# A change to a kernel

A Trainium2 kernel in Tile. Each change is traced through the code before it is run; then its result is given, and at the end why.

## The inputs

From the reference program:

~~~python
D_MODEL = 1024
BATCH = 1
SEQ = 256
DEPTH = 2
N_MIXERS = 4
HEADS_PER_GROUP = 4
GROUP_WIDTH = D_MODEL // N_MIXERS
HD = GROUP_WIDTH // HEADS_PER_GROUP
MIX_WIDTH = N_MIXERS * GROUP_WIDTH
NSA_HEADS = HEADS_PER_GROUP
NSA_CMP_LEN = 32
NSA_CMP_STRIDE = 16
NSA_CMP_HIDDEN = 4 * HD
NSA_SEL_LEN = 64
NSA_TOPK = 16
NSA_WINDOW = 512
DIFF_HEADS = HEADS_PER_GROUP
DIFF_QK_DIM = HD // 2
DIFF_V_DIM = HD
GLA_HEADS = HEADS_PER_GROUP
GLA_DK = HD // 2
GLA_DV = HD
GLA_GATE_RANK = 16
GLA_TAU = 16.0
HG_HEADS = HEADS_PER_GROUP
HG_DK = HD
HG_DV = HD
CHUNK = 64
Q_BLOCK = 128
D_FF = 7 * D_MODEL // 2
N_EXPERTS = 8
TOP_K = 2
D_FF_EXPERT = 7 * D_MODEL // 2
PLE_DIM = 256
EPS = 1e-6
NEG = -1e30
BIG = 1e30
IN_COLS = sum(IN_SPLITS)
kernel_name = 'hybrid_nsa_diff_gla_hgrn2_moe_block'
~~~

The reference program's inputs, by name, type and shape:

~~~text
x: float32 [1, 256, 1024]
p: float32 [2, 1, 256, 256]
norm_attn: float32 [2, 1024]
w_in: float32 [2, 1024, 3228]
w_out: float32 [2, 1024, 1024]
nsa_cmp_pos: float32 [2, 2, 32, 64]
nsa_cmp_w1: float32 [2, 2, 2048, 256]
nsa_cmp_w2: float32 [2, 2, 256, 64]
nsa_qk_gain: float32 [2, 4, 64]
diff_qk_gain: float32 [2, 2, 32]
diff_lambda: float32 [2, 4, 32]
diff_norm: float32 [2, 64]
gla_w_gate2: float32 [2, 16, 128]
gla_b_gate: float32 [2, 128]
gla_norm: float32 [2, 64]
hgrn_lb_logits: float32 [2, 256]
hgrn_norm: float32 [2, 64]
norm_ffn: float32 [2, 1024]
ffn_w_gate: float32 [1, 1024, 3584]
ffn_w_up: float32 [1, 1024, 3584]
ffn_w_down: float32 [1, 3584, 1024]
moe_router: float32 [1, 1024, 8]
moe_w_gate: float32 [1, 8, 1024, 3584]
moe_w_up: float32 [1, 8, 1024, 3584]
moe_w_down: float32 [1, 8, 3584, 1024]
ple_norm: float32 [2, 1024]
ple_w_gate: float32 [2, 1024, 1024]
ple_w_proj: float32 [2, 256, 1024]
~~~

## The kernel

This version passes the check below. Parts that the changes do not touch are left out, as marked.

~~~python
import math
from bisect import bisect
from contextlib import ExitStack, contextmanager
import numpy as np
import concourse.bass as bass
import concourse.tile as tile
from concourse import mybir
from concourse._compat import with_exitstack
F32 = mybir.dt.float32
F32R = mybir.dt.float32r
BF16 = mybir.dt.bfloat16
U8 = mybir.dt.uint8
I32 = mybir.dt.int32
U32 = mybir.dt.uint32
AF = mybir.ActivationFunctionType
ALU = mybir.AluOpType
AX = mybir.AxisListType
P = 128
D = 1024
NK = D // P
DEPTH = 2
EPS = 1e-6
NEG = -1e30
N_EXP = 8
NB = 7
RAW = 2048
PAR = {}
_o = 0
for _n, _w in (("lam", 128), ("dn", 64), ("gn", 64), ("rn", 64), ("lb", 512), ("cg", 6), ("pos", 32),
               ("w2", 256), ("wg2", 128), ("router", 64)):
    PAR[_n] = slice(_o, _o + _w)
    _o += _w
NPAR = _o
CF = {}
_o = 0
for _n, _w in (("ident", 128), ("esel", 3 * 10), ("rsel", 3 * 128), ("sel", 64), ("dup", 256), ("hm2", 2),
               ("hm4", 4), ("hm2m", 2), ("hm4m", 4), ("hm4s", 4), ("valid", 2), ("iota", 128), ("iota8", 8)):
    CF[_n] = slice(_o, _o + _w)
    _o += _w
NCF = _o
CB = {}
_o = 0
for _n, _w in (("ident", 128), ("causal", 128), ("cmp", 64), ("tri", 128), ("ones", 128), ("bd", 256)):
    CB[_n] = slice(_o, _o + _w)
    _o += _w
NCB = _o
QS = (((0, 1, 2, 3),), ((0, 1), (2, 3)))
W = (50.0, 58.0, 34.0, 18.0)
LEVELS = (256, 128, 64, 32, 16, 8, 4, 2)
@with_exitstack
def decoder_trunk(ctx: ExitStack, tc: tile.TileContext, A, out, stop=None, tap=None):
    nc = tc.nc
    sb = ctx.enter_context(tc.tile_pool(name="sb", bufs=1))
    ps = ctx.enter_context(tc.tile_pool(name="ps", bufs=1, space=bass.MemoryType.PSUM))
    dr = ctx.enter_context(tc.tile_pool(name="dr", bufs=1, space=bass.MemoryType.DRAM))
    BUFS = {"raw": 3, "hi": 2, "lo": 2, "x": 2, "g": 1, "par": 1, "sm": 24, "sm2": 4, "d": 2, "c": 4, "e": 2}
    MIXER = {"A2": (4, 2048), "S1": (4, 1024), "A1": (2, 1024), "k2": (3, 2048), "ll": (2, 3168), "q": (5, 4096),
             "k1": (3, 1024), "S8": (4, 8192), "at": (6, 1024), "F1": (1, 1024), "Vt": (1, 7168), "mix": (1, 8192)}
    FFN = ({"S1": (14, 1024), "hi+": (2, 8192), "lo+": (2, 8192), "raw+": (5, 8192), "S8": (2, 8192),
            "S2": (4, 2048)},
           {"hi+": (1, 8192), "lo+": (1, 8192), "S8": (2, 8192), "raw+": (8, 8192), "S1": (4, 1024),
            "S2": (6, 2048)})
    count = [0]
    turn = {}
    phase = {}
    @contextmanager
    def phase_pool(name, bufs):
        with tc.tile_pool(name=name, bufs=1, reuse_waits="tile") as pool:
            for tag, (n, size) in bufs.items():
                count[0] += 1
                pool.tile([P, size // 4], F32, name=f"{tag}_{count[0]}", tag=tag, bufs=n)
            phase.update(pool=pool, bufs={tag: n for tag, (n, _) in bufs.items()})
            turn.update(hi=-1, lo=-1)
            yield
            phase.clear()
    def T(tag, shape, dt=F32, keep=False):
        count[0] += 1
        name = f"{tag}_{count[0]}"
        if phase and tag + "+" in phase["bufs"] and not keep:
            n = BUFS[tag] + phase["bufs"][tag + "+"]
            turn[tag] = (turn.get(tag, -1) + 1) % n
            if turn[tag] >= BUFS[tag]:
                return phase["pool"].tile(shape, dt, name=name, tag=tag + "+", bufs=n - BUFS[tag])
        if tag in BUFS:
            return sb.tile(shape, dt, name=name, tag=tag, bufs=BUFS[tag])
        return phase["pool"].tile(shape, dt, name=name, tag=tag, bufs=phase["bufs"][tag])
    def PS(tag, shape, dt=F32):
        count[0] += 1
        return ps.tile(shape, dt, name=f"p{tag}_{count[0]}", tag="p" + tag, bufs=BUFS[tag])
    V, S, G, PE = nc.vector, nc.scalar, nc.gpsimd, nc.tensor
    def f(ap):
        return ap.bitcast(F32)
    def act_copy(o, i, scale=1.0):
        return S.activation(o, i, AF.Copy, scale=scale)
    plan = []
    def plan_layer(i):
# ... lines 97 to 102 left out
        plan.extend(A["w_out"][i, t] for t in range(4))
        ends.append(len(plan))
        plan.extend((A["p"][i], A["ple_proj"][i]))
        if i == 0:
# ... lines 107 to 110 left out
        else:
            gu = [(e, b) for e in range(N_EXP) for b in range(NB)]
            for n, (e, b) in enumerate(gu):
                plan.extend(A["moe_gu"][e, b, t] for t in range(4))
                if n:
                    e1, b1 = gu[n - 1]
                    plan.extend(A["moe_dn"][e1, 2 * b1 + t] for t in range(2))
            plan.extend(A["moe_dn"][N_EXP - 1, 2 * (NB - 1) + t] for t in range(2))
        plan.extend(A["ple_gate"][i, t] for t in range(4))
        ends.append(len(plan))
    ends = []
    for i in range(DEPTH):
        plan_layer(i)
    ring = []
    at = [0, 0]
    def load_next():
        if at[0] < len(plan):
            src = plan[at[0]]
            n = src.shape[1]
            t = T("raw", [P, RAW], keep=bisect(ends, at[0]) != bisect(ends, at[1]))
            nc.sync.dma_start(t[:, :n], src)
            ring.append(t[:, :n])
            at[0] += 1
    def pop():
        while at[0] < min(at[1] + BUFS["raw"] + phase["bufs"].get("raw+", 0) - 1, len(plan)) or at[0] <= at[1]:
            load_next()
        at[1] += 1
        return ring.pop(0)
    last = {}
    def split(x, o_hi, o_lo, note=True):
        a = act_copy(o_hi, x)
        b = V.tensor_tensor(o_lo, x, f(o_hi), op=ALU.subtract)
        if note:
            last.update(act=a, dve=b)
        return a, b
    ready = []
    fence = {}
    def ahead(n, parts=2):
        ready.extend([pop_split(parts) for _ in range(n)])
    def hold():
        fence.update(last)
    def after(ins, eng):
        if eng in fence:
            tc.add_manual_dep(ins.ins, fence[eng].ins.name,
                              mybir.DependencyInfo(mybir.DependencyClass.NoSync, mybir.DependencyReason.DATA),
                              reason="order")
    def pop_split(parts=2):
        if ready:
            return ready.pop(0)
        r = pop()
        n = r.shape[1]
        hi, lo = T("hi", [P, RAW], F32R)[:, :n], T("lo", [P, RAW], F32R)[:, :n]
        for c in range(0, n, n // parts):
            cs = slice(c, c + n // parts)
            a, b = split(r[:, cs], hi[:, cs], lo[:, cs], False)
            after(a, "act")
            after(b, "dve")
        return hi, lo
    def mm3(o, lh, ll, rh, rl, start, stop):
        PE.matmul(o, lh, rh, start=start, stop=False)
        PE.matmul(o, lh, rl, start=False, stop=False)
        PE.matmul(o, ll, rh, start=False, stop=stop)
    def mm(o, l, r, start=True, stop=True):
        PE.matmul(o, l, r, start=start, stop=stop, skip_group_check=True)
    h = sb.tile([P, 2, D], F32, name="h")
    cf = sb.tile([P, NCF], F32, name="cf")
    nc.sync.dma_start(h[:, 0, :], A["x"][0])
    nc.sync.dma_start(cf[:, :P], A["const_f"][:, :P])
    one = sb.tile([P, 1], F32, name="one")
    V.memset(one, 1.0)
    ident = cf[:, CF["ident"]]
    def transpose(o, i):
        PE.transpose(o, i, ident[:i.shape[0], :i.shape[0]])
    mhalf = sb.tile([P, 8], F32, name="mhalf")
    V.memset(mhalf, -0.5)
    def rstd(ss, n, w):
        r = T("sm", [P, w])
        V.tensor_scalar(r[:n], ss[:n], EPS, None, op0=ALU.add)
        G.tensor_tensor(r[:n], r[:n], mhalf[:n, :w], op=ALU.pow)
        return r
    def gain_row(name, i):
        g = T("g", [P, D])
        src = A[name]
        nc.scalar.dma_start(g, bass.AP(tensor=src.tensor, offset=src.offset + i * D, ap=[[0, P], [1, D]]))
        return g
    def norm(g, cn, x, t):
        ss = T("sm", [P, 2])
        for q in range(2):
            cols = slice(q * 512, (q + 1) * 512)
            S.activation(cn[:, t, cols], h[:, t, cols], AF.Square, scale=1.0 / 32.0, accum_out=ss[:, q:q + 1])
        rs = T("sm", [P, 1])
        V.scalar_tensor_tensor(rs, ss[:, 0:1], EPS, ss[:, 1:2], op0=ALU.add, op1=ALU.add)
        G.tensor_tensor(rs, rs, mhalf[:, :1], op=ALU.pow)
        for q in range(2):
            cols = slice(q * 512, (q + 1) * 512)
            V.scalar_tensor_tensor(cn[:, t, cols], h[:, t, cols], rs, g[:, cols], op0=ALU.mult, op1=ALU.mult)
            transposed(cn, t, q, *x)
    def two():
        return T("x", [P, NK, 256], F32R), T("x", [P, NK, 256], F32R)
    def transposed(x, t, q, xh, xl):
        pt = PS("e", [P, 4, P])
        for c in range(4):
            transpose(pt[:, c, :], x[:, t, (4 * q + c) * P:(4 * q + c + 1) * P])
        split(pt, xh[:, 4 * q:4 * q + 4, t * P:(t + 1) * P], xl[:, 4 * q:4 * q + 4, t * P:(t + 1) * P])
    g_next = gain_row("norm_attn", 0)
    nc.sync.dma_start(h[:, 1, :], A["x"][1])
    cb = sb.tile([P, NCB], BF16, name="cb")
    msk = sb.tile([P, 7, 64], U8, name="msk")
    tcat = sb.tile([P, 9 * P], F32R, name="tcat")
    identb = cb[:, CB["ident"]]
    def late_consts():
        nc.scalar.dma_start(cf[:, P:], A["const_f"][:, P:])
        nc.scalar.dma_start(cb, A["const_b"])
        tf = T("S8", [P, 9 * P + 7 * 64])
        nc.scalar.dma_start(tf, A["const_t"])
        V.tensor_copy(tcat, tf[:, :9 * P])
        V.tensor_copy(msk.rearrange("p a b -> p (a b)"), tf[:, 9 * P:])
    def product_part(acc, q, xh, xl, w=None, ts=(0, 1)):
        wh, wl = [v.rearrange("p (k n) -> p k n", k=2) for v in w or pop_split()]
        for t in ts:
            for kk in range(2):
                for n in range(2):
                    k = 2 * q + kk
                    mm3(acc[t][n], xh[:, k, t * P:(t + 1) * P], xl[:, k, t * P:(t + 1) * P],
                        wh[:, kk, n * 512:(n + 1) * 512], wl[:, kk, n * 512:(n + 1) * 512],
                        k == 0, k == NK - 1)
                yield 1.3
    def now(stream):
        while True:
            try:
                next(stream)
            except StopIteration as e:
                return e.value
    def weave(*streams):
        left = {n: [g, 0.0, total] for n, (g, total) in enumerate(streams)}
        values = [None] * len(streams)
        while left:
            for n in sorted(left, key=lambda n: left[n][1] / left[n][2]):
                try:
                    w = next(left[n][0])
                except StopIteration as e:
                    values[n] = e.value
                    del left[n]
                    break
                if w:
                    left[n][1] += w
                    break
            else:
                raise RuntimeError("the streams wait for each other")
        return values
    def mixers(i, g_attn):
        lam_init = 0.8 - 0.6 * math.exp(-0.3 * i)
        par = T("par", [P, NPAR])
        if i == 0:
            load_next()
            load_next()
        nc.scalar.dma_start(par, A["params"][i])
        if i == 0:
            late_consts()
        cg = par[:, PAR["cg"]]
        cn = T("S8", [P, 2, D])
        xh, xl = two()
        ahead(2)
        for t in range(2):
            norm(g_attn, cn, (xh, xl), t)
        Vt = T("Vt", [P, 2, 896])
        mix = T("mix", [P, 2, D])
        v_slc, v_win, d_v, g_v, r_i = 0, 64, 128, 384, 640
        dup = cf[:, CF["dup"]]
        def t_group():
            acc = [PS("d", [P, 424]) for _ in range(2)]
            for q in range(2):
                yield from t_part(acc, q, (0, 1))
            return acc
        def t_part(acc, q, ts, w=None):
            wh, wl = [v.rearrange("p (k n) -> p k n", k=4) for v in w or pop_split()]
            for kk in range(4):
                for t in ts:
                    k = 4 * q + kk
                    mm3(acc[t], xh[:, k, t * P:(t + 1) * P], xl[:, k, t * P:(t + 1) * P],
                        wh[:, kk, :], wl[:, kk, :], k == 0, k == NK - 1)
                yield 0.55 * len(ts)
        def c_pair():
            wh, wl = pop_split()
            wh = wh.rearrange("p (k n) -> p k n", k=NK)
            wl = wl.rearrange("p (k n) -> p k n", k=NK)
            o = PS("d", [P, 2, 256])
            for c in range(2):
                for k in range(NK):
                    mm3(o[:, c, :], wh[:, k, c * P:(c + 1) * P], wl[:, k, c * P:(c + 1) * P],
                        xh[:, k, :], xl[:, k, :], k == 0, k == NK - 1)
                    if k % 4 == 3:
                        yield 1.3
            return o
        gz = T("S8", [P, 2, 2, 396])
        z, ls = gz[:, 0], gz[:, 1]
        gl = T("sm2", [P, 2, 16])
        acc = [PS("d", [P, 424]) for _ in range(2)]
        w = [pop_split() for _ in range(2)]
        for t in range(2):
            for q in range(2):
                now(t_part(acc, q, (t,), w[q]))
            V.tensor_copy(gl[:, t, :], acc[t][:, 268:284])
            act_copy(z[:, t, :268], acc[t][:, :268])
# ... lines 315 to 321 left out
        pst = PS("c", [P, 2, 10])
        o = now(c_pair())
        sq = T("S1", [P, 256])
        S.activation(sq, o[:, 0, :], AF.Square)
# ... lines 326 to 329 left out
        act_copy(kv, o[:, 1, :])
        o = now(c_pair())
        sq = T("A2", [P, 2, 256])
        S.activation(sq, o, AF.Square)
# ... lines 334 to 363 left out
        def spread(dst, src, m, n):
            V.tensor_tensor(dst, src.unsqueeze(1).to_broadcast([P, n, 256]),
                            m.unsqueeze(2).to_broadcast([P, n, 256]), op=ALU.mult)
# ... lines 367 to 381 left out
        qn = T("q", [P, 4, 256])
        rn = now(queries(2, mgn, cf[:, CF["hm2m"]], 64.0 ** -0.5, [qn, qn]))
        pd = PS("e", [P, 2, 256])
        for j in range(2):
# ... lines 386 to 396 left out
        for j in range(2):
            for l in range(16):
                if l % 8 == 0:
                    w1 = pop().rearrange("p (l n) -> p l n", n=256)
                gq = 2 * j + l % 2
                PE.matmul(ph[32 * gq:32 * gq + 32, :], Xc[:, j, l, :], w1[:, l % 8, :],
                          start=l < 2, stop=l >= 14, skip_group_check=True)
        hs = T("S1", [P, 256])
        V.tensor_copy(hs, ph)
# ... lines 406 to 410 left out
        S.activation(sg, pht, AF.Exp, scale=-1.0)
# ... lines 412 to 434 left out
        S.activation(kcT, pkc, AF.Copy, scale=cg[:, 2:3])
# ... lines 436 to 446 left out
        S.activation(ls, ls, AF.Exp, scale=-1.0)
        S.activation(ls, ls, AF.Ln, bias=one)
# ... lines 449 to 453 left out
        if i > 0:
# ... lines 455 to 462 left out
            S.activation(ls[:, :, :256], zf, AF.Ln)
        lh, ll = T("ll", [P, 2, 396], F32R), T("ll", [P, 2, 396], F32R)
        split(ls, lh, ll)
        pk = PS("c", [P, 2, 256])
        for c in range(2):
# ... lines 468 to 471 left out
        def finish(m, t, po):
            osl = mix[:, t, m * 256:(m + 1) * 256].rearrange("p (h d) -> p h d", d=64)
            s2 = T("F1", [P, 4, 64])
            S.activation(s2, po, AF.Square, scale=0.125)
            ss = T("sm", [P, 4])
            V.tensor_reduce(ss, s2, axis=AX.X, op=ALU.add)
            rs = rstd(ss, P, 4)
            if m == 1:
                V.tensor_tensor(osl, po, ngain.unsqueeze(1).to_broadcast([P, 4, 64]), op=ALU.mult)
            else:
                V.tensor_tensor(osl, po, osl, op=ALU.mult)
            V.tensor_tensor(osl, osl, rs.unsqueeze(2).to_broadcast([P, 4, 64]), op=ALU.mult)
        ngain = T("sm2", [P, 64])
        S.mul(ngain, par[:, PAR["dn"]], 1.0 - lam_init)
        def scores(qs, heads, t, ka):
            o = PS("c", [P, len(heads), (t + 1) * P])
            for a, hd in enumerate(heads):
                mm(o[:, a, :], qs[:, hd, t * P:(t + 1) * P], ka[:, :(t + 1) * P], True, False)
                mm(o[:, a, t * P:], identb, cb[:, CB["causal"]], False, True)
            return o
        def softmax(o, sc):
            n = o.shape[1]
            mx = T("sm", [P, 4])[:, :n]
            V.tensor_reduce(mx, o, axis=AX.X, op=ALU.max)
            V.scalar_tensor_tensor(mx, mx, -1.0, sc, op0=ALU.mult, op1=ALU.mult)
            p = T("A2", [P, n, o.shape[2]])
            sm = T("sm", [P, 4])[:, :n]
            for a in range(n):
# ... lines 500 to 504 left out
        def turned(t, p, on_act):
            n = p.shape[1]
            pt = PS("c", [P, n, t + 1, P])
            for a in range(n):
                for kb in range(t + 1):
                    transpose(pt[:, a, kb, :], p[:, a, kb * P:(kb + 1) * P])
            s = T("A2", [P, n, t + 1, P])
            if on_act:
                act_copy(s, pt)
            else:
                V.tensor_copy(s, pt)
            return s
        def weighted(po, s, vof):
            for a in range(s.shape[1]):
                for kb in range(s.shape[2]):
                    mm(po[:, a, :], s[:, a, kb, :], vof(a, kb), kb == 0, kb == s.shape[2] - 1)
        def nsa_cmp(t):
            osl = mix[:, t, 0:256].rearrange("p (h d) -> p h d", d=64)
            pc = PS("c", [P, 4, 32])
            for a in range(4):
                mm(pc[:, a, :], qn[:, a, t * P:(t + 1) * P], kcT, True, False)
                mm(pc[:, a, :], identb, cb[:, CB["cmp"]][:, t * 32:(t + 1) * 32], False, True)
            p, r = softmax(pc, rn[:, t, :])
            V.tensor_tensor(r, r, nsg[:, t, :, 0], op=ALU.mult)
# ... lines 529 to 559 left out
        def differential(t, c, hs):
# ... lines 561 to 563 left out
            W = T("A1", [P, n, (t + 1) * P])
# ... lines 565 to 588 left out
        def halves(ap, B):
            return ap.rearrange("p (b s r) -> p b s r", s=2, r=B // 2)
        def decays(c):
            src = slice(268, 396) if c == 0 else slice((c - 1) * P, c * P)
            E = T("S8", [P, 8, 256])
            sc = 1.0 / 16.0 if c == 0 else 1.0
            for t in range(2):
                for n in range(2):
                    o = PS("e", [P, 4, P])
                    r = tcat[:, (t + 4 * n) * P:(t + 4 * n + 4) * P]
                    mm(o, lh[:, t, src], r, True, False)
                    mm(o, ll[:, t, src], r, False, True)
                    if t == 0:
                        S.activation(E[:, 4 * n:4 * n + 4, :P], o, AF.Exp, scale=sc)
# ... lines 603 to 607 left out
                    yield 0.5
            kk = kg[:, 0, :] if c == 0 else kr[:, c - 1, :]
            for n, B in enumerate(LEVELS):
                lo = halves(E[:, n, :], B)[:, :, 0, :]
                G.tensor_tensor(lo, lo, halves(kk, B)[:, :, 0, :], op=ALU.mult)
            return E
        def head_pair(E, q, d):
            Z = T("S8", [P, 2, 8, P])
            for n, B in enumerate(LEVELS):
                r = B // 2
                up = halves(E[:, n, :], B)[:, :, 1, :].unsqueeze(1).to_broadcast([P, 2, 256 // B, r])
# ... lines 619 to 622 left out
            for t in range(2):
                V.tensor_tensor(at_[t], ident.unsqueeze(1).to_broadcast([P, 2, P]),
                                d[:, t, :].unsqueeze(2).to_broadcast([P, 2, P]), op=ALU.mult)
                for ns in ((7, 6, 5, 4), (3, 2, 1)):
                    pl = PS("e", [P, len(ns), 2, 64])
                    for j, n in enumerate(ns):
                        mm(pl[:, j, :, :], E[:, n, t * P:(t + 1) * P], Z[:, :, n, t * 64:(t + 1) * 64])
                    for j, n in enumerate(ns):
                        B = LEVELS[n]
# ... lines 632 to 641 left out
        def linear_out(m, at4, vcol, ts=(0, 1)):
            for t in ts:
                po = PS("e", [P, 4, 64])
                for a in range(4):
                    at_ = at4[a // 2]
                    vs = slice(vcol + a * 64, vcol + a * 64 + 64)
                    if t:
                        mm(po[:, a, :], at_[2][:, a % 2, :], Vt[:, 0, vs], True, False)
                    mm(po[:, a, :], at_[t][:, a % 2, :], Vt[:, t, vs], t == 0, True)
                finish(m, t, po)
                yield 1.5
        done = set()
        dq = [T("q", [P, 4, 256]) for _ in range(2)]
        qg, qr = T("q", [P, 4, 256]), T("q", [P, 4, 256])
# ... lines 656 to 658 left out
        def dense():
            rd.append((yield from queries(4, mgd, cf[:, CF["hm4m"]], 32.0 ** -0.5, dq)))
            done.add("dq")
            o = yield from c_pair()
            V.tensor_copy(kg[:, 0, :], o[:, 0, :])
            spread(qg, o[:, 1, :], cf[:, CF["hm4s"]], 4)
            V.scalar_tensor_tensor(self_g, o[:, 1, :], 32.0 ** -0.5, kg[:, 0, :], op0=ALU.mult, op1=ALU.mult)
            done.add("g")
            o = yield from c_pair()
            for c in range(2):
# ... lines 669 to 678 left out
            V.tensor_copy(d0, pd0)
            done.add("r")
            acc = yield from t_group()
            for t in range(2):
                act_copy(Vt[:, t, 140:564], acc[t])
            done.add("T1")
            acc = yield from t_group()
            for t in range(2):
# ... lines 687 to 689 left out
            gain(2, "gn")
            done.add("T2")
            acc = yield from t_group()
            for t in range(2):
                act_copy(Vt[:, t, 732:], acc[t][:, :164])
                silu(mix[:, t, 768:], acc[t][:, 164:420])
            gain(3, "rn")
            done.add("dense")
        def silu(o, x):
            S.activation(o, x, AF.Exp, scale=-1.0)
            G.tensor_scalar(o, o, 1.0, None, op0=ALU.add)
            V.reciprocal(o, o)
            V.tensor_tensor(o, o, x, op=ALU.mult)
        def gain(m, nm):
            sl = mix[:, :, m * 256:(m + 1) * 256].rearrange("p t (h d) -> p t h d", d=64)
            G.tensor_tensor(sl, sl, par[:, PAR[nm]].unsqueeze(1).unsqueeze(1).to_broadcast([P, 2, 4, 64]),
                            op=ALU.mult)
        def softmaxes():
# ... lines 708 to 713 left out
            for n in range(len(units) + 2):
                if n < len(units):
                    u = units[n]
                    if u[0] is differential:
                        yield from need("dq")
                        yield from need("T1")
                    going.append(u[0](*u[1:]))
                for w in sorted(going[max(0, n - 2):n + 1], key=going.index, reverse=True):
                    yield next(w)
            done.add("softmaxes")
        def linear():
            yield from need("g")
            E = yield from decays(0)
# ... lines 727 to 729 left out
            E = yield from decays(1)
            yield from need("T2")
            yield from linear_out(2, (a0, a1), g_v)
            done.add("gla")
            a0 = yield from head_pair(E, qr[:, 0:2, :], d0[:, :, 4:6])
            E = yield from decays(2)
            a1 = yield from head_pair(E, qr[:, 2:4, :], d0[:, :, 6:8])
            return a0, a1
        def need(what):
            while what not in done:
                yield 0
        mh, ml, oacc = [], [], []
        def turn_part(q, t):
            pt = PS("d", [P, 2, P])
            for c in range(2):
                transpose(pt[:, c, :], mix[:, t, (2 * q + c) * P:(2 * q + c + 1) * P])
            ks, tk = slice(2 * q, 2 * q + 2), slice(t * P, (t + 1) * P)
            split(pt, mh[0][:, ks, tk], ml[0][:, ks, tk])
        def project(q):
            for t in range(2):
                turn_part(q, t)
            return product_part(oacc, q, mh[0], ml[0])
        def outputs():
            yield from need("softmaxes")
            yield from need("dense")
            mh.append(T("x", [P, NK, 256], F32R))
            ml.append(T("x", [P, NK, 256], F32R))
            oacc.extend([PS("c", [P, 512]) for _ in range(2)] for _ in range(2))
            yield from project(0)
            yield from project(1)
            yield from need("gla")
            yield from project(2)
        g_ffn = gain_row("norm_ffn", i)
        _, _, (a0, a1), _ = weave((dense(), W[0]), (softmaxes(), W[1]), (linear(), W[2]), (outputs(), W[3]))
        w = pop_split()
        for t in range(2):
            now(linear_out(3, (a0, a1), r_i, (t,)))
            turn_part(3, t)
            now(product_part(oacc, 3, mh[0], ml[0], w, (t,)))
        if tap:
            tap(i, "mix", mix)
        return par, g_ffn, oacc
    def layer(i, g_attn):
        with phase_pool(f"mixers{i}", MIXER):
            given = mixers(i, g_attn)
        with phase_pool(f"ffn{i}", FFN[i]):
            return feed_forward(i, *given)
    def feed_forward(i, par, g_ffn, acc):
        ahead((4, 3)[i], 4)
        pTh, pTl = [v.rearrange("p (k n) -> p k n", k=2) for v in pop_split()]
        wh, wl = pop_split()
        wh = wh.rearrange("p (k n) -> p k n", k=2)
        wl = wl.rearrange("p (k n) -> p k n", k=2)
        cn, pp = T("S8", [P, 2, D]), T("S8", [P, 2, D])
        xh, xl = two()
        for t in range(2):
            add_to_h(acc, t)
            norm(g_ffn, cn, (xh, xl), t)
            for n in range(2):
                o = PS("d", [P, 512])
                for k in range(2):
                    mm3(o, pTh[:, k, t * P:(t + 1) * P], pTl[:, k, t * P:(t + 1) * P],
                        wh[:, k, n * 512:(n + 1) * 512], wl[:, k, n * 512:(n + 1) * 512], k == 0, k == 1)
                act_copy(pp[:, t, n * 512:(n + 1) * 512], o)
        hold()
        if tap:
            tap(i, "h1", h)
        g_ple = gain_row("ple_norm", i)
        if i == 0:
            acc = ffn(xh, xl)
        else:
            acc = None
            moe(cn, xh, xl, par)
        cn = T("S8", [P, 2, D])
        xh, xl = two()
        ahead(2)
        for t in range(2):
            if acc:
                add_to_h(acc, t)
            norm(g_ple, cn, (xh, xl), t)
            if t == 0:
                hold()
        if tap:
            tap(i, "h2", h)
        g_attn = gain_row("norm_attn", i + 1) if i + 1 < DEPTH else None
        acc = [[PS("c", [P, 512]) for _ in range(2)] for _ in range(2)]
        for qs in QS[i]:
            w = [pop_split() for _ in qs]
            for t in range(2):
                for q, wq in zip(qs, w):
                    now(product_part(acc, q, xh, xl, wq, (t,)))
        for t in range(2):
            for n in range(2):
                cols = slice(n * 512, (n + 1) * 512)
                gs = T("S2", [P, 512])
                last = S.activation(gs, acc[t][n], AF.Sigmoid)
                V.tensor_tensor(gs, gs, pp[:, t, cols], op=ALU.mult)
                V.tensor_tensor(h[:, t, cols], h[:, t, cols], gs, op=ALU.add)
                if i + 1 == DEPTH:
                    nc.sync.dma_start(out[t][:, cols], h[:, t, cols])
        if i + 1 < DEPTH:
            p = S.preload_act_table_set(ACT_SET)
            tc.add_manual_dep(p.ins, last.ins.name, mybir.DependencyInfo(mybir.DependencyClass.NoSync,
                              mybir.DependencyReason.DATA), reason="table")
        if tap:
            tap(i, "h3", h)
        return g_attn
    def add_to_h(acc, t):
        for n in range(2):
            hs = h[:, t, n * 512:(n + 1) * 512]
            V.tensor_tensor(hs, hs, acc[t][n], op=ALU.add)
    def lower_bound(par):
        l0, l1 = par[:, PAR["lb"]][:, :256], par[:, PAR["lb"]][:, 256:]
        m, p0, lb = (T("S1", [P, 256]) for _ in range(3))
        V.tensor_tensor(m, l0, l1, op=ALU.max)
        V.tensor_tensor(p0, l0, m, op=ALU.subtract)
        S.activation(p0, p0, AF.Exp)
        V.tensor_tensor(lb, l1, m, op=ALU.subtract)
        S.activation(lb, lb, AF.Exp)
        V.tensor_tensor(m, p0, lb, op=ALU.add)
        V.reciprocal(m, m)
        V.tensor_tensor(p0, p0, m, op=ALU.mult)
        V.tensor_tensor(lb, lb, m, op=ALU.mult)
        V.tensor_tensor(lb, p0, lb, op=ALU.add)
        V.tensor_tensor(lb, lb, p0, op=ALU.subtract)
        return lb
    def ffn(xh, xl):
        acc = [[PS("c", [P, 512]) for _ in range(2)] for _ in range(2)]
        pend = []
        def down(n):
            w = [[v.rearrange("p (k n) -> p k n", k=2) for v in pop_split()] for _ in range(n)]
            u = [pend.pop(0) for _ in range(2 * n)]
            for t in range(2):
                for j, (hh, hl) in enumerate(u):
                    wh, wl = w[j // 2]
                    for n in range(2):
                        mm3(acc[t][n], hh[:, t * P:(t + 1) * P], hl[:, t * P:(t + 1) * P],
                            wh[:, j % 2, n * 512:(n + 1) * 512], wl[:, j % 2, n * 512:(n + 1) * 512],
                            done[t] == 0, done[t] == 27)
                    done[t] += 1
        done = [0, 0]
        def gate_up():
            wh, wl = pop_split()
            wh = wh.rearrange("p (g k n) -> p g k n", g=2, k=NK)
            wl = wl.rearrange("p (g k n) -> p g k n", g=2, k=NK)
            o = PS("d", [P, 2, 256])
            for g in range(2):
                for k in range(NK):
                    mm3(o[:, g, :], wh[:, g, k, :], wl[:, g, k, :], xh[:, k, :], xl[:, k, :],
                        k == 0, k == NK - 1)
            s = T("S1", [P, 256])
            S.activation(s, o[:, 0, :], AF.Silu)
            V.tensor_tensor(s, s, o[:, 1, :], op=ALU.mult)
            hh, hl = T("S1", [P, 256], F32R), T("S1", [P, 256], F32R)
            split(s, hh, hl)
            pend.append((hh, hl))
        for f2 in range(12):
            gate_up()
            gate_up()
            down(1)
        for _ in range(4):
            gate_up()
        down(2)
        return acc
    def moe(cn, xh, xl, par):
        r2 = T("S1", [P, NK, 16], F32R)
        rt = par[:, PAR["router"]].rearrange("p (k e) -> p k e", e=8)
        split(rt, r2[:, :, :8], r2[:, :, 8:])
        pr = PS("e", [16, 256])
        for k in range(NK):
            for n, x in enumerate((xh, xl)):
                mm(pr, r2[:, k, :], x[:, k, :], k + n == 0, k + n == NK)
        prs = T("S1", [16, 256])
        act_copy(prs, pr)
        pl = PS("e", [P, 2, 16])
        for t in range(2):
            transpose(pl[:, t, :], prs[:, t * P:(t + 1) * P])
        lg = sb.tile([P, 2, 8], F32, name="lg")
        pls = T("sm2", [P, 2, 8])
        V.tensor_copy(pls, pl[:, :, 8:])
        V.tensor_tensor(lg, pl[:, :, :8], pls, op=ALU.add)
        mx = sb.tile([P, 2, 8], F32, name="mx")
        ix = sb.tile([P, 2, 8], U32, name="ix")
        ixf = sb.tile([P, 2, 8], F32, name="ixf")
        wt = sb.tile([P, 2, 2], F32, name="wt")
        comb = sb.tile([P, 2, 8], F32, name="comb")
        oh = sb.tile([P, 2, 2, 8], F32, name="oh")
        pos = sb.tile([P, 2, 8], F32, name="pos")
        iota8 = cf[:, CF["iota8"]]
        for t in range(2):
            V.max(mx[:, t, :], lg[:, t, :])
            V.max_index(ix[:, t, :], mx[:, t, :], lg[:, t, :])
        V.tensor_copy(ixf, ix)
        V.tensor_tensor(oh, iota8.unsqueeze(1).unsqueeze(1).to_broadcast([P, 2, 2, 8]),
                        ixf[:, :, :2].unsqueeze(3).to_broadcast([P, 2, 2, 8]), op=ALU.is_equal)
        ohb = sb.tile([P, 2, 8], BF16, name="ohb")
        V.tensor_tensor(ohb, oh[:, :, 0, :], oh[:, :, 1, :], op=ALU.add)
        pp = PS("e", [P, 3, 8])
        tri, ones = cb[:, CB["tri"]], cb[:, CB["ones"]]
        mm(pp[:, 0, :], tri, ohb[:, 0, :])
        mm(pp[:, 1, :], ones, ohb[:, 0, :], True, False)
        mm(pp[:, 1, :], tri, ohb[:, 1, :], False, True)
        mm(pp[:, 2, :], ones, ohb[:, 0, :], True, False)
        mm(pp[:, 2, :], ones, ohb[:, 1, :], False, True)
        V.scalar_tensor_tensor(pos, pp[:, :2, :], 1.0, ohb, op0=ALU.add, op1=ALU.mult)
        V.tensor_scalar(pos, pos, -1.0, None, op0=ALU.add)
        most = sb.tile([P, 1], F32, name="most")
        V.tensor_reduce(most, pp[:, 2, :], axis=AX.X, op=ALU.max)
        over = sb.tile([P, 1], I32, name="over")
        V.tensor_scalar(over, most, float(P), None, op0=ALU.is_gt)
        iota = cf[:, CF["iota"]]
        def weights():
            V.tensor_tensor(wt[:, :, 1], mx[:, :, 1], mx[:, :, 0], op=ALU.subtract)
            S.activation(wt[:, :, 1], wt[:, :, 1], AF.Exp)
            V.tensor_scalar(wt[:, :, 0], wt[:, :, 1], 1.0, None, op0=ALU.add)
            V.reciprocal(wt[:, :, 0], wt[:, :, 0])
            V.tensor_tensor(wt[:, :, 1], wt[:, :, 1], wt[:, :, 0], op=ALU.mult)
            for t in range(2):
                V.tensor_scalar(comb[:, t, :], oh[:, t, 0, :], wt[:, t, 0:1], None, op0=ALU.mult)
                V.scalar_tensor_tensor(comb[:, t, :], oh[:, t, 1, :], wt[:, t, 1:2], comb[:, t, :],
                                       op0=ALU.mult, op1=ALU.add)
# ... lines 951 to 971 left out
        hid, acc = {}, {}
        def gate_up(e, b):
            gh, gl = xg[e]
            o = [PS("c", [P, 512]) for _ in range(2)]
            for g in range(2):
                for q in range(2):
                    wh, wl = pop_split(1 if (e, b) > (0, 0) else 2)
                    wh = wh.rearrange("p (k n) -> p k n", k=4)
                    wl = wl.rearrange("p (k n) -> p k n", k=4)
                    for kk in range(4):
                        k = 4 * q + kk
                        mm3(o[g], gh[:, k, :], gl[:, k, :], wh[:, kk, :], wl[:, kk, :],
                            k == 0, k == NK - 1)
            s = T("S2", [P, 512])
            S.activation(s, o[0], AF.Silu)
            V.tensor_tensor(s, s, o[1], op=ALU.mult)
            hid[e, b] = s
        def down(e, b):
            s = hid.pop((e, b))
            pt = PS("e", [P, 4, P])
            for c in range(4):
                transpose(pt[:, c, :], s[:, c * P:(c + 1) * P])
            hh, hl = T("S2", [P, 4, P], F32R), T("S2", [P, 4, P], F32R)
            split(pt, hh, hl)
            if b == 0:
                acc[e] = [PS("d", [P, 512]) for _ in range(2)]
            for q in range(2):
                wh, wl = pop_split(1 if (e, b) > (0, 0) else 2)
                wh = wh.rearrange("p (k n) -> p k n", k=2)
                wl = wl.rearrange("p (k n) -> p k n", k=2)
                for kk in range(2):
                    c = 2 * q + kk
                    for n in range(2):
                        mm3(acc[e][n], hh[:, c, :], hl[:, c, :], wh[:, kk, n * 512:(n + 1) * 512],
                            wl[:, kk, n * 512:(n + 1) * 512], b == 0 and c == 0, b == NB - 1 and c == 3)
            if b == NB - 1:
                scatter(e)
        def scatter(e):
            st = sel.pop(e)
            y = []
            for n in range(2):
                y.append((T("S2", [P, 512], F32R), T("S2", [P, 512], F32R)))
                split(acc[e][n], *y[n])
            for t in range(2):
                for n in range(2):
                    o = PS("e", [P, 512])
                    mm(o, st[:, t, :], y[n][0], True, False)
                    mm(o, st[:, t, :], y[n][1], False, True)
                    hs = h[:, t, n * 512:(n + 1) * 512]
                    V.scalar_tensor_tensor(hs, o, comb[:, t, e:e + 1], hs, op0=ALU.mult, op1=ALU.add)
        weights()
        spill(cn, pos, comb, over)
        last = None
        for e in range(N_EXP):
            for b in range(NB):
# ... lines 1027 to 1029 left out
                if b == 4 and e + 1 < N_EXP:
                    gather(e + 1)
                gate_up(e, b)
                if last is not None:
                    down(*last)
                last = (e, b)
        down(*last)
    def spill(cn, pos, comb, over):
        iota = cf[:, CF["iota"]]
        rv = nc.values_load(over[0:1, 0:1], min_val=0, max_val=1)
        with tc.If(rv > 0):
            pd = dr.tile([N_EXP, P, 4], F32, name="slots")
            pk = sb.tile([P, N_EXP, 4], F32, name="pk")
# ... lines 1043 to 1045 left out
            nc.sync.dma_start(pd.rearrange("e p c -> p e c"), pk)
            with tc.For_i(0, N_EXP, 1) as e:
                pc = T("sm", [P, 1, 4])
                nc.sync.dma_start(pc, pd[bass.ds(e, 1)].rearrange("e p c -> p e c"))
# ... lines 1050 to 1101 left out
    ACT_SET = "natural_log_exp_and_others"
    S.preload_act_table_set(ACT_SET)
    g = g_next
    for i in range(DEPTH):
        g = layer(i, g)
T_COLS = ((2460, 2716), (640, 652), (1932, 1948), (448, 512), (576, 640), (1164, 1420), (1676, 1932),
          (1948, 2204), (2716, 2972), (2972, 3228))
C_COLS = ((384, 448), (512, 576), (256, 320), (320, 384), (908, 1164), (0, 256), (652, 908), (1548, 1676),
          (1420, 1548), (2204, 2460))
def _constants():
    r = np.arange(P)
    cf = np.zeros((P, NCF), np.float32)
    cf[:, CF["ident"]] = np.eye(P)
    esel = np.zeros((P, 3, 10), np.float32)
    rsel = np.zeros((P, 3, P), np.float32)
    row = 0
    for c, w in enumerate((64, 32, 32)):
        for b in range(P // w):
            esel[b * w:(b + 1) * w, c, row] = 1.0 / w
# ... lines 1121 to 1140 left out
    cb = np.zeros((P, NCB), np.float32)
    cb[:, CB["ident"]] = np.eye(P)
    cb[:, CB["causal"]] = np.where(r[None] <= r[:, None], 0.0, NEG)
    ok = np.zeros((P, 2, 32), bool)
    for t in range(2):
        for n in range(15):
            ok[:, t, n] = 16 * n + 31 <= t * P + r
    ok[:, 0, 0] = True
    cb[:, CB["cmp"]] = np.where(ok, 0.0, NEG).reshape(P, 64)
    cb[:, CB["tri"]] = r[:, None] < r[None]
    cb[:, CB["ones"]] = 1.0
    cb[:, CB["bd"]] = np.repeat(np.eye(4), 32, 0).repeat(64, 1)
    m = np.zeros((P, 7, 64), np.float32)
    for n, B in enumerate(LEVELS[1:]):
        i = r[r % B >= B // 2]
        m[:, n] = (r[:, None] // B == i[None] // B) & (r[:, None] % B < B // 2)
    def seg(B, tok):
        t = np.zeros((P, P), np.float32)
        for i in range(P):
            g = tok + i
            mid = g // B * B + B // 2
            lo, up = (mid, g) if g >= mid else (g + 1, mid - 1)
            for s in range(max(lo - tok, 0), min(up - tok, P - 1) + 1):
                t[s, i] = 1.0
        return t
    tc_ = np.stack([seg(256, 0)] + [seg(B, 0) for B in LEVELS[1:]] + [seg(256, P)], 1)
    return cf, cb.astype(ml_dtypes.bfloat16), np.concatenate([tc_.reshape(P, -1), m.reshape(P, -1)], 1)
def _layout(x, p, norm_attn, w_in, w_out, nsa_cmp_pos, nsa_cmp_w1, nsa_cmp_w2, nsa_qk_gain, diff_qk_gain,
# ... lines 1169 to 1171 left out
    L = DEPTH
# ... lines 1173 to 1183 left out
    def pairs(w):
        s = w.shape[:-2]
        return c(np.moveaxis(w.reshape(*s, w.shape[-2] // 256, 2, P, D), -3, -2).reshape(*s, -1, P, RAW))
    o["w_out"] = pairs(w_out)
    o["cmp_w1"] = c(nsa_cmp_w1.reshape(L, 2, 2, 8, P, 256).transpose(0, 1, 2, 4, 3, 5).reshape(L, 4, P, RAW))
# ... lines 1189 to 1193 left out
    mg = np.empty((N_EXP, NB, 2, 2, P, 4, 512), moe_w_gate.dtype)
    for g, w in enumerate((moe_w_gate[0], moe_w_up[0])):
        mg[:, :, g] = w.reshape(N_EXP, 2, 4, P, NB, 512).transpose(0, 4, 1, 3, 2, 5)
    o["moe_gu"] = mg.reshape(N_EXP, NB, 4, P, RAW)
# ... lines 1198 to 1220 left out
def kernel(**inputs):
    import concourse.bacc as _bacc
    from concourse.bass_utils import run_bass_kernel_spmd as _run
    ins = _layout(**{k: np.asarray(v) for k, v in inputs.items()})
    nc = _bacc.Bacc("TRN2", target_bir_lowering=False, num_devices=1, dynamic_dma_scratch_size=1024)
    arrays, args = {}, {}
    for name, a in ins.items():
        arrays[f"in_{name}_dram"] = a
        args[name] = nc.dram_tensor(f"in_{name}_dram", a.shape, mybir.dt.from_np(a.dtype),
                                    kind="ExternalInput").ap()
    out = nc.dram_tensor("out_0_dram", (2, P, D), F32, kind="ExternalOutput").ap()
    with tile.TileContext(nc, schedule_with_timeline_sim=True) as tc:
        decoder_trunk(tc, args, out)
    r = _run(nc, [arrays], core_ids=[0])
    return r.results[0]["out_0_dram"].reshape(1, 256, D)
~~~

## The check

Each version is built for the chip and then run in the instruction-level simulator with its race detector on. The run must end, and the outputs must be finite and agree with the reference within bounds. A version can fail by a data race, a semaphore race, a deadlock, NaN or inf, wrong values, a read of memory that it has not written, or a refusal by the build. The simulator fills memory that was never written with NaN and refuses most reads of bytes that still belong to an earlier tile. Tile gives a tile its slot at its first write; tiles of one tag take their slots in the order in which the code first writes them, while other ready work may be reordered; a deadlock over slots is found when the kernel is built. The race detector takes semaphore waits and drains, with what follows from them, as order. Queue order serves between TensorE's matmuls and transposes, except in the row-tile case below; on another engine it does not order a compute instruction's write after an earlier compute instruction's read, whatever the distance. It also counts as data races, when nothing orders them, two engines on one PSUM bank and 32-partition quadrant, reads included; two matmuls from different row tiles of one tiling mode into one bank and quadrant; and two Pool instructions in which different Q7 cores both read or both write the same 16 partitions, the cores being counted from each operand's start partition. A wait on an engine's compute instruction covers its earlier compute instructions. Most reads of SBUF or PSUM bytes last written under another tensor's name are refused, padding included.

## Change 1, to the kernel above

~~~diff
--- before.py
+++ after.py
@@ -44,7 +44,6 @@
     CB[_n] = slice(_o, _o + _w)
     _o += _w
 NCB = _o
-QS = (((0, 1, 2, 3),), ((0, 1), (2, 3)))
 W = (50.0, 58.0, 34.0, 18.0)
 LEVELS = (256, 128, 64, 32, 16, 8, 4, 2)
 @with_exitstack
@@ -149,11 +148,24 @@
         ready.extend([pop_split(parts) for _ in range(n)])
     def hold():
         fence.update(last)
+    def follow(ins, before):
+        tc.add_manual_dep(ins.ins, before.ins.name,
+                          mybir.DependencyInfo(mybir.DependencyClass.NoSync, mybir.DependencyReason.DATA),
+                          reason="order")
     def after(ins, eng):
         if eng in fence:
-            tc.add_manual_dep(ins.ins, fence[eng].ins.name,
-                              mybir.DependencyInfo(mybir.DependencyClass.NoSync, mybir.DependencyReason.DATA),
-                              reason="order")
+            follow(ins, fence[eng])
+    @contextmanager
+    def in_order():
+        line.append(None)
+        yield
+        line.clear()
+    line = []
+    def pe(ins):
+        if line:
+            if line[0]:
+                follow(ins, line[0])
+            line[0] = ins
     def pop_split(parts=2):
         if ready:
             return ready.pop(0)
@@ -167,11 +179,11 @@
             after(b, "dve")
         return hi, lo
     def mm3(o, lh, ll, rh, rl, start, stop):
-        PE.matmul(o, lh, rh, start=start, stop=False)
-        PE.matmul(o, lh, rl, start=False, stop=False)
-        PE.matmul(o, ll, rh, start=False, stop=stop)
+        pe(PE.matmul(o, lh, rh, start=start, stop=False))
+        pe(PE.matmul(o, lh, rl, start=False, stop=False))
+        pe(PE.matmul(o, ll, rh, start=False, stop=stop))
     def mm(o, l, r, start=True, stop=True):
-        PE.matmul(o, l, r, start=start, stop=stop, skip_group_check=True)
+        pe(PE.matmul(o, l, r, start=start, stop=stop, skip_group_check=True))
     h = sb.tile([P, 2, D], F32, name="h")
     cf = sb.tile([P, NCF], F32, name="cf")
     nc.sync.dma_start(h[:, 0, :], A["x"][0])
@@ -180,7 +192,7 @@
     V.memset(one, 1.0)
     ident = cf[:, CF["ident"]]
     def transpose(o, i):
-        PE.transpose(o, i, ident[:i.shape[0], :i.shape[0]])
+        pe(PE.transpose(o, i, ident[:i.shape[0], :i.shape[0]]))
     mhalf = sb.tile([P, 8], F32, name="mhalf")
     V.memset(mhalf, -0.5)
     def rstd(ss, n, w):
@@ -273,6 +285,8 @@
         ahead(2)
         for t in range(2):
             norm(g_attn, cn, (xh, xl), t)
+        if i:
+            follow(S.preload_act_table_set(ACT_SET), last["act"])
         Vt = T("Vt", [P, 2, 896])
         mix = T("mix", [P, 2, D])
         v_slc, v_win, d_v, g_v, r_i = 0, 64, 128, 384, 640
@@ -802,7 +816,7 @@
             moe(cn, xh, xl, par)
         cn = T("S8", [P, 2, D])
         xh, xl = two()
-        ahead(2)
+        ahead((2, 1)[i])
         for t in range(2):
             if acc:
                 add_to_h(acc, t)
@@ -813,24 +827,19 @@
             tap(i, "h2", h)
         g_attn = gain_row("norm_attn", i + 1) if i + 1 < DEPTH else None
         acc = [[PS("c", [P, 512]) for _ in range(2)] for _ in range(2)]
-        for qs in QS[i]:
-            w = [pop_split() for _ in qs]
-            for t in range(2):
-                for q, wq in zip(qs, w):
-                    now(product_part(acc, q, xh, xl, wq, (t,)))
+        w = [pop_split() for _ in range(4)]
+        with in_order():
+            for q in range(8):
+                now(product_part(acc, q % 4, xh, xl, w[q % 4], (q // 4,)))
         for t in range(2):
             for n in range(2):
                 cols = slice(n * 512, (n + 1) * 512)
                 gs = T("S2", [P, 512])
-                last = S.activation(gs, acc[t][n], AF.Sigmoid)
+                S.activation(gs, acc[t][n], AF.Sigmoid)
                 V.tensor_tensor(gs, gs, pp[:, t, cols], op=ALU.mult)
                 V.tensor_tensor(h[:, t, cols], h[:, t, cols], gs, op=ALU.add)
                 if i + 1 == DEPTH:
                     nc.sync.dma_start(out[t][:, cols], h[:, t, cols])
-        if i + 1 < DEPTH:
-            p = S.preload_act_table_set(ACT_SET)
-            tc.add_manual_dep(p.ins, last.ins.name, mybir.DependencyInfo(mybir.DependencyClass.NoSync,
-                              mybir.DependencyReason.DATA), reason="table")
         if tap:
             tap(i, "h3", h)
         return g_attn
@@ -856,17 +865,17 @@
     def ffn(xh, xl):
         acc = [[PS("c", [P, 512]) for _ in range(2)] for _ in range(2)]
         pend = []
-        def down(n):
+        def down(n, turns=None):
             w = [[v.rearrange("p (k n) -> p k n", k=2) for v in pop_split()] for _ in range(n)]
             u = [pend.pop(0) for _ in range(2 * n)]
-            for t in range(2):
-                for j, (hh, hl) in enumerate(u):
-                    wh, wl = w[j // 2]
-                    for n in range(2):
-                        mm3(acc[t][n], hh[:, t * P:(t + 1) * P], hl[:, t * P:(t + 1) * P],
-                            wh[:, j % 2, n * 512:(n + 1) * 512], wl[:, j % 2, n * 512:(n + 1) * 512],
-                            done[t] == 0, done[t] == 27)
-                    done[t] += 1
+            for t, j in turns or [(t, j) for t in range(2) for j in range(2 * n)]:
+                hh, hl = u[j]
+                wh, wl = w[j // 2]
+                for n in range(2):
+                    mm3(acc[t][n], hh[:, t * P:(t + 1) * P], hl[:, t * P:(t + 1) * P],
+                        wh[:, j % 2, n * 512:(n + 1) * 512], wl[:, j % 2, n * 512:(n + 1) * 512],
+                        done[t] == 0, done[t] == 27)
+                done[t] += 1
         done = [0, 0]
         def gate_up():
             wh, wl = pop_split()
@@ -887,9 +896,12 @@
             gate_up()
             gate_up()
             down(1)
-        for _ in range(4):
+        gate_up()
+        gate_up()
+        with in_order():
             gate_up()
-        down(2)
+            gate_up()
+            down(2, ((0, 0), (0, 1), (0, 2), (1, 0), (0, 3), (1, 1), (1, 2), (1, 3)))
         return acc
     def moe(cn, xh, xl, par):
         r2 = T("S1", [P, NK, 16], F32R)
~~~

### Trace

1. The diff, in order.
- `QS` removed: it had grouped the `ple_gate` pieces, four at once for layer 0 and two plus two for layer 1.
- `follow`, `in_order`, `line`, `pe` added: while `line` is non-empty, each wrapped TensorE instruction gets a NoSync edge to the previous one.
- `mm3`, `mm`, `transpose` pass their instruction through `pe`.
- `mixers`: for `i` > 0, a table preload follows `last["act"]`.
- `feed_forward`: `ahead(2)` becomes `ahead((2, 1)[i])`. Touches tags `raw`, `hi`, `lo`.
- `feed_forward`: four `pop_split()` calls come first, then eight `product_part` calls inside `in_order()`. Touches `hi`/`hi+`, `lo`/`lo+` and the four `c` PSUM tiles. The old preload and the local `last` are removed.
- `ffn.down` gets `turns`; the last two `gate_up` calls and `down(2, ...)` are put in `in_order()`.

2. Names and the edge helper. `line` is assigned after `in_order` is defined but before any call. `line.append(None)` makes the list truthy, so the first matmul finds `line[0]` None and only stores itself; the second gets an edge to the first, and so on. `line.clear()` ends the chain at block exit. The generators inside are run to their end by `now`, so every matmul of a call is traced within the block. The edges always point backward in code order, so the chain alone forms no cycle; a cycle needs another kind of edge going the other way.

3. The moved preload. Is `last["act"]` bound to the right thing? `feed_forward` no longer assigns `last`, and the printed lines of `mixers` do not assign it, so it is the outer dict. `norm` ends in `transposed`, whose `split` notes `a`, a ScalarE Copy. Both instructions are on ScalarE, and `ACT_SET` is assigned before the first `layer(i, g)`. The functions between the Sigmoid and the preload are Square and Copy. The Trainium skill on ScalarE names copy as a filler present in every set, and says a pass puts a load before every activation that needs one. The preload writes no tile. This place closes.

4. `ffn.down(2, turns)`. The twelve `down(1)` calls put `done[t]` at 24 for both `t`. The turns list holds (0,0), (0,1), (0,2), (1,0), (0,3), (1,1), (1,2), (1,3): four for each `t`, each `j` once per `t`. `done[0]` goes 24 to 27 at (0,3), where `stop` is set; `done[1]` reaches 27 at (1,3). `start` is true only at count 0, far earlier. The default list uses `range(2 * n)` before the inner `for n` rebinds `n`. The counts close.

5. Slots for that `ffn` block. `FFN[0]` has `"hi+": (2, 8192)`, and `BUFS["hi"]` is 2, so four pairs can be live. The last two `gate_up` calls each need one pair, and `down(2)` needs two. Going in order, gate_up 3 and 4 hold two, and the two down pieces take the other two, whose former owners, gate_up 1 and 2, come before the chain. `S1` holds 14 tiles: eight `hh`/`hl` for the four pending units plus `s` tiles, as before. Nothing the chain needs is freed only by a later member of the chain. Closed by `"hi+": (2, 8192)`.

6. The gate product in layer 0. Four pairs from `w = [pop_split() for _ in range(4)]`, two of them already made by `ahead(2)`. Four slots of `hi` and four of `lo` exist, and the preceding owners are `ffn` pieces whose matmuls lie before this block. `q` = 0..3 runs `t` = 0 with pieces 0..3; `q` = 4..7 runs `t` = 1. `k == 0` occurs at piece 0 for each `t`, and `k == 7` at piece 3. All four pieces fit, so layer 0 completes.

7. The same block in layer 1. `FFN[1]` reads `"hi+": (1, 8192), "lo+": (1, 8192)`. In `T`, `n = BUFS[tag] + phase["bufs"][tag + "+"]` is 2 + 1 = 3. A `hi` tile is 128 x 2048 F32R, 8192 bytes per partition, a full slot. So three `hi` and three `lo` tiles can be live. Do four pieces have to be live together?

8. Live ranges in layer 1. Piece `w[0]` is read at `q` = 0 (`t` = 0) and again at `q` = 4 (`t` = 1). Pieces 1, 2, 3 are read at 1 and 5, 2 and 6, 3 and 7. A tile's release depends on all its accessors, so `w[0]` is not released before the matmuls of `q` = 4, and `w[1]`, `w[2]` not before 5 and 6. `w[3]` is first read at `q` = 3. Its `split` writes must therefore find a slot before `q` = 3 can run.

9. Which slot can `w[3]` take? Turns run mod 3, with turns 0 and 1 in tag `hi` and turn 2 in `hi+`.
- Start at turn 0: pieces are `hi`, `hi`, `hi+`, `hi`; the fourth needs the slot of piece 0 or 1.
- Start at turn 1: `hi`, `hi+`, `hi`, `hi`; the fourth needs that of piece 0 or 2.
- Start at turn 2: `hi+`, `hi`, `hi`, `hi+`; the fourth needs that of piece 0.
In every case the slot frees only after matmuls of `q` >= 4. The starting turn, which left-out lines of `moe` might shift, does not matter.

10. Could the `t` = 1 matmuls on piece 0 go ahead of `q` = 3? Without edges they could: they write `acc[1]`, while `q` = 3 writes `acc[0]`. The removed two-plus-two grouping asked for only two pieces at a time. Now `in_order()` puts each matmul behind the previous one, so the first matmul of `q` = 4 carries `follow(ins, line[0])` to the last matmul of `q` = 3. The cycle is: `q` = 3 waits for the split into `w[3]`; that split waits for the release of a piece among 0..2; that release waits for a matmul of `q` >= 4; that matmul follows `q` = 3.

11. Does `ahead((2, 1)[i])` relieve this? It only makes piece 0 early; the list still calls `pop_split()` four times, popping that one from `ready` and making three more. No tile is dropped, since `w` keeps every piece for its `t` = 1 use. `keep` is not passed for `hi`/`lo`, and no further slots come from elsewhere. The raw ring is not the limit: `raw` has 3 + 8 slots.

12. Weighing. The preload move, the `turns` order and layer 0's block all close. Layer 1's gate product needs four live pairs in three slots while the chain forbids the out-of-order matmuls that would free one. This holds on every schedule, and a slot deadlock is found at build time, before any simulated run could meet another fault. The forecast is a deadlock.

Verdict before the run: it deadlocks (chance of passing: 4 in 100).

### Result

The version deadlocked.

~~~text
DeadlockException: Deadlock detected!
Tile hi_2789_14640 (needed by I-14642, InstActivation from kernel.py::93) is waiting for a slot of tag 'hi+' of pool 'ffn1' (bufs=1); all of that tag's slots are held by hi_2771_14574.
If the tiles on a line above must be live at the same time, raise bufs= for their tag or give some of them another tag.
  line 1244, in kernel: with tile.TileContext(nc, schedule_with_timeline_sim=True) as tc:
~~~

## Trying a fix

Steps 7 to 10 found this fault. Counting back from `hi_2789`, the waiting tile is `w[3]`'s, and the holder `hi_2771` is the piece that `ahead(1)` made, `w[0]`: step 9's third case, with `ffn1`'s `hi+` at `bufs=1`. The order has to read `w[0]` for the last time before `w[3]`.

~~~diff
--- before.py
+++ after.py
@@ -830,5 +830,5 @@
         w = [pop_split() for _ in range(4)]
         with in_order():
-            for q in range(8):
+            for q in ((0, 1, 2, 3, 4, 5, 6, 7), (0, 1, 2, 4, 3, 5, 6, 7))[i]:
                 now(product_part(acc, q % 4, xh, xl, w[q % 4], (q // 4,)))
         for t in range(2):
~~~

In layer 1 the second use of `w[0]`, `q` = 4, now precedes `q` = 3. From any starting turn, the fourth piece shares the tag of `w[0]`, so that slot frees before the chain needs `w[3]`. Each `t` still takes its pieces in ascending order, so `start` and `stop` stay right. Layer 0 and all space totals are unchanged. The remaining risk is a fault in the moved preload or the rest of the chain that the build had not reached. Chance of passing: 90 in 100.

The patched version passed the check.

The run confirms that piece 0's second use before `q` = 3 ends the slot cycle; the patched version was not run on a chip. It cures the fault with as many order edges as before. In layer 1 it gives up part of the change: one `t` = 1 call now precedes the end of the `t` = 0 sums. No other printed place needs mending. The preload and the `ffn` order passed only together with the rest, so neither is proven alone.

## Why change 1 failed

The deciding rule comes from Tile's slot handling: a tile's slot is released only after all its accessors, and a NoSync edge counts in the ordering just as a data dependency does. Before the change, the second row of `QS` asked for two pieces at a time in layer 1, and no added edge tied each TensorE call to the one before it.

On a chip. The build stops while the instructions are being ordered, so no program exists and nothing reaches a chip.

The trace in hindsight. The forecast of a deadlock was right, and steps 8 to 10 decided it.

Step 9 left the starting turn open because lines of `moe` are left out, but covered all three starts; the message settles it as the third. The preload, the `ffn` block with its `turns` and layer 0's gate product stand unchanged in the patched version, and its passing run supports steps 3 to 6 taken together.

To carry over. When a change fixes the order of instructions that read rotating tiles, count, for each tile, that tile and the earlier ones of its tag whose last read comes after its first read in that order, and compare with the slots that the tag has in each layer.
